# Layer-0 differential attention: query transposes moved from the tensor engine to vector-engine block transposes and a DRAM bounce

A Trainium2 kernel in raw Bass, reviewed for correctness before it was run.

## The reference

~~~python
import math
import jax, jax.numpy as jnp
from jax import lax
import numpy as np
D_MODEL = 1024
BATCH = 1
SEQ = 256
DEPTH = 2
N_A_LAYERS = DEPTH // 2
N_B_LAYERS = DEPTH - N_A_LAYERS
DIFF_HEADS = 8
DIFF_SUB_DIM = D_MODEL // (2 * DIFF_HEADS)
DIFF_V_DIM = 2 * DIFF_SUB_DIM
SWA_Q_HEADS = 16
SWA_KV_HEADS = 2
SWA_HEAD_DIM = D_MODEL // SWA_Q_HEADS
SWA_GROUP = SWA_Q_HEADS // SWA_KV_HEADS
SWA_KV_WIDTH = SWA_KV_HEADS * SWA_HEAD_DIM
WINDOW = 128
BLOCK = 128
D_FF = 2816
ROPE_THETA = 500000.0
ROT_DIM = SWA_HEAD_DIM // 4
NORM_EPS = 1e-5
kernel_name = "yoco_diffattn_swa_sink_macaron"
def rms_norm(x, g):
    xf = x.astype(jnp.float32)
    y = xf * lax.rsqrt(jnp.mean(xf * xf, axis=-1, keepdims=True) + NORM_EPS)
    return (y * g.astype(jnp.float32)).astype(x.dtype)
def rope_tables(positions):
    inv_freq = ROPE_THETA ** (-jnp.arange(0, ROT_DIM, 2, dtype=jnp.float32) / ROT_DIM)
    ang = positions.astype(jnp.float32)[..., None] * inv_freq
    return jnp.cos(ang), jnp.sin(ang)
def apply_partial_rope(x, cos, sin):
    half = cos.shape[-1]
    rot = 2 * half
    bshape = cos.shape[:2] + (1,) * (x.ndim - 3) + (half,)
    c = cos.reshape(bshape).astype(x.dtype)
    s = sin.reshape(bshape).astype(x.dtype)
    x1 = x[..., :half]
    x2 = x[..., half:rot]
    return jnp.concatenate([x1 * c - x2 * s, x2 * c + x1 * s, x[..., rot:]], axis=-1)
def swiglu(x, w_gate, w_up, w_down):
    return (jax.nn.silu(x @ w_gate) * (x @ w_up)) @ w_down
def diff_attention(u, w_qkv, w_o, lq1, lk1, lq2, lk2, g_sub, cos, sin, lambda_init):
    B, S, _ = u.shape
    nblk = S // BLOCK
    qkv = u @ w_qkv
    q, k, v = jnp.split(qkv, [D_MODEL, 2 * D_MODEL], axis=-1)
    q = apply_partial_rope(q.reshape(B, S, DIFF_HEADS, 2, DIFF_SUB_DIM), cos, sin)
    k = apply_partial_rope(k.reshape(B, S, DIFF_HEADS, 2, DIFF_SUB_DIM), cos, sin)
    v = v.reshape(B, S, DIFF_HEADS, DIFF_V_DIM)
    f32 = jnp.float32
    lam = (jnp.exp(jnp.sum(lq1.astype(f32) * lk1.astype(f32)))
           - jnp.exp(jnp.sum(lq2.astype(f32) * lk2.astype(f32))) + lambda_init)
    scale = DIFF_SUB_DIM ** -0.5
    q_blocks = q.reshape(B, nblk, BLOCK, DIFF_HEADS, 2, DIFF_SUB_DIM).transpose(1, 0, 2, 3, 4, 5)
    key_idx = jnp.arange(S)
    def one_block(args):
        q_blk, blk = args
        s = jnp.einsum('bqhcd,bkhcd->bhcqk', q_blk, k).astype(f32) * scale
        q_idx = blk * BLOCK + jnp.arange(BLOCK)
        causal = key_idx[None, :] <= q_idx[:, None]
        p = jax.nn.softmax(jnp.where(causal, s, -jnp.inf), axis=-1)
        a = p[:, :, 0] - lam * p[:, :, 1]
        return jnp.einsum('bhqk,bkhe->bqhe', a.astype(v.dtype), v)
    o = lax.map(one_block, (q_blocks, jnp.arange(nblk)))
    o = o.transpose(1, 0, 2, 3, 4).reshape(B, S, DIFF_HEADS, DIFF_V_DIM)
    o = rms_norm(o, g_sub) * (1.0 - lambda_init)
    return o.reshape(B, S, D_MODEL) @ w_o
def banded(t):
    B, S = t.shape[:2]
    tb = t.reshape(B, S // BLOCK, BLOCK, SWA_KV_HEADS, SWA_HEAD_DIM)
    prev = jnp.concatenate([jnp.zeros_like(tb[:, :1]), tb[:, :-1]], axis=1)
    return jnp.concatenate([prev, tb], axis=2)
def shared_kv(h, g_kv, w_k, b_k, w_v, b_v, cos, sin):
    B, S, _ = h.shape
    u = rms_norm(h, g_kv)
    k = apply_partial_rope((u @ w_k + b_k).reshape(B, S, SWA_KV_HEADS, SWA_HEAD_DIM), cos, sin)
    v = (u @ w_v + b_v).reshape(B, S, SWA_KV_HEADS, SWA_HEAD_DIM)
    return banded(k), banded(v)
def band_mask(nblk):
    i = jnp.arange(BLOCK)[:, None]
    j = jnp.arange(2 * BLOCK)[None, :]
    dist = i + BLOCK - j
    in_win = (dist >= 0) & (dist < WINDOW)
    has_prev = (jnp.arange(nblk) > 0)[:, None, None]
    return in_win[None] & (has_prev | (j >= BLOCK)[None])
def swa_sink_attention(u, w_q, b_q, sinks, w_o, b_o, k_band, v_band, cos, sin):
    B, S, _ = u.shape
    nblk = S // BLOCK
    q = apply_partial_rope((u @ w_q + b_q).reshape(B, S, SWA_Q_HEADS, SWA_HEAD_DIM), cos, sin)
    q = q.reshape(B, nblk, BLOCK, SWA_KV_HEADS, SWA_GROUP, SWA_HEAD_DIM)
    f32 = jnp.float32
    s = jnp.einsum('bnqhgd,bnkhd->bnhgqk', q, k_band).astype(f32) * (SWA_HEAD_DIM ** -0.5)
    mask = band_mask(nblk)[None, :, None, None]
    s = jnp.where(mask, s, -jnp.inf)
    sink = sinks.astype(f32).reshape(1, 1, SWA_KV_HEADS, SWA_GROUP, 1, 1)
    m = jnp.maximum(jnp.max(s, axis=-1, keepdims=True), sink)
    p = jnp.exp(s - m)
    p = p / (jnp.sum(p, axis=-1, keepdims=True) + jnp.exp(sink - m))
    o = jnp.einsum('bnhgqk,bnkhd->bnqhgd', p.astype(v_band.dtype), v_band)
    return o.reshape(B, S, D_MODEL) @ w_o + b_o
def setup_inputs(seed: int = 0) -> dict:
    key = jax.random.key(seed)
    ks = iter(jax.random.split(key, 40))
    f32 = jnp.float32
    def dense(shape, fan_in):
        return jax.random.normal(next(ks), shape, f32) * (fan_in ** -0.5)
    def gain(shape):
        return 1.0 + 0.02 * jax.random.normal(next(ks), shape, f32)
    def small(shape, s):
        return s * jax.random.normal(next(ks), shape, f32)
    x = jax.random.normal(next(ks), (BATCH, SEQ, D_MODEL), f32)
    offsets = jax.random.randint(next(ks), (BATCH, 1), 0, 4096, dtype=jnp.int32)
    positions = jnp.arange(SEQ, dtype=jnp.int32)[None, :] + offsets
    return {
        "x": x,
        "positions": positions,
        "ln_ffn1": gain((DEPTH, D_MODEL)),
        "ffn1_w_gate": dense((DEPTH, D_MODEL, D_FF), D_MODEL),
        "ffn1_w_up": dense((DEPTH, D_MODEL, D_FF), D_MODEL),
        "ffn1_w_down": dense((DEPTH, D_FF, D_MODEL), D_FF),
        "ln_mix": gain((DEPTH, D_MODEL)),
        "ln_ffn2": gain((DEPTH, D_MODEL)),
        "ffn2_w_gate": dense((DEPTH, D_MODEL, D_FF), D_MODEL),
        "ffn2_w_up": dense((DEPTH, D_MODEL, D_FF), D_MODEL),
        "ffn2_w_down": dense((DEPTH, D_FF, D_MODEL), D_FF),
        "a_w_qkv": dense((N_A_LAYERS, D_MODEL, 3 * D_MODEL), D_MODEL),
        "a_w_o": dense((N_A_LAYERS, D_MODEL, D_MODEL), D_MODEL),
        "a_lambda_q1": small((N_A_LAYERS, DIFF_SUB_DIM), 0.1),
        "a_lambda_k1": small((N_A_LAYERS, DIFF_SUB_DIM), 0.1),
        "a_lambda_q2": small((N_A_LAYERS, DIFF_SUB_DIM), 0.1),
        "a_lambda_k2": small((N_A_LAYERS, DIFF_SUB_DIM), 0.1),
        "a_subln": gain((N_A_LAYERS, DIFF_V_DIM)),
        "b_w_q": dense((N_B_LAYERS, D_MODEL, D_MODEL), D_MODEL),
        "b_b_q": small((N_B_LAYERS, D_MODEL), 0.02),
        "b_sinks": small((N_B_LAYERS, SWA_Q_HEADS), 0.5),
        "b_w_o": dense((N_B_LAYERS, D_MODEL, D_MODEL), D_MODEL),
        "b_b_o": small((N_B_LAYERS, D_MODEL), 0.02),
        "kv_norm": gain((D_MODEL,)),
        "kv_w_k": dense((D_MODEL, SWA_KV_WIDTH), D_MODEL),
        "kv_b_k": small((SWA_KV_WIDTH,), 0.02),
        "kv_w_v": dense((D_MODEL, SWA_KV_WIDTH), D_MODEL),
        "kv_b_v": small((SWA_KV_WIDTH,), 0.02),
        "final_norm": gain((D_MODEL,)),
    }
def reference(x, positions, ln_ffn1, ffn1_w_gate, ffn1_w_up, ffn1_w_down, ln_mix, ln_ffn2,
              ffn2_w_gate, ffn2_w_up, ffn2_w_down, a_w_qkv, a_w_o, a_lambda_q1, a_lambda_k1,
              a_lambda_q2, a_lambda_k2, a_subln, b_w_q, b_b_q, b_sinks, b_w_o, b_b_o,
              kv_norm, kv_w_k, kv_b_k, kv_w_v, kv_b_v, final_norm):
    cos, sin = rope_tables(positions)
    h = x
    k_band = None
    v_band = None
    for layer in range(DEPTH):
        h = h + 0.5 * swiglu(rms_norm(h, ln_ffn1[layer]), ffn1_w_gate[layer],
                             ffn1_w_up[layer], ffn1_w_down[layer])
        u = rms_norm(h, ln_mix[layer])
        if layer < N_A_LAYERS:
            a = layer
            lambda_init = 0.8 - 0.6 * math.exp(-0.3 * layer)
            h = h + diff_attention(u, a_w_qkv[a], a_w_o[a], a_lambda_q1[a], a_lambda_k1[a],
                                   a_lambda_q2[a], a_lambda_k2[a], a_subln[a], cos, sin,
                                   lambda_init)
        else:
            b = layer - N_A_LAYERS
            h = h + swa_sink_attention(u, b_w_q[b], b_b_q[b], b_sinks[b], b_w_o[b], b_b_o[b],
                                       k_band, v_band, cos, sin)
        h = h + 0.5 * swiglu(rms_norm(h, ln_ffn2[layer]), ffn2_w_gate[layer],
                             ffn2_w_up[layer], ffn2_w_down[layer])
        if layer == N_A_LAYERS - 1:
            k_band, v_band = shared_kv(h, kv_norm, kv_w_k, kv_b_k, kv_w_v, kv_b_v, cos, sin)
    return rms_norm(h, final_norm)
_drawn_inputs = setup_inputs
def setup_inputs(seed=0):
    import zlib
    import numpy as np
    out = dict(_drawn_inputs(seed))
    spreads = {}
    factors = {'ln_ffn1': 4.238,
     'ln_ffn2': 6.343,
     'a_subln': 4.293,
     'b_b_q': 8.0,
     'b_sinks': 28.689,
     'b_b_o': 31.84,
     'kv_norm': 8.0,
     'kv_b_k': 59.708,
     'kv_b_v': 35.688,
     'final_norm': 7.506}
    for name, (base, spread) in spreads.items():
        noise = np.random.default_rng([zlib.crc32(name.encode()), seed]).standard_normal(out[name].shape)
        drawn = base * np.exp(spread * noise) if base else spread * noise
        out[name] = __import__('jax').numpy.asarray(drawn.astype(out[name].dtype))
    for name, factor in factors.items():
        out[name] = (out[name] * factor).astype(out[name].dtype)
    return out
~~~

## The kernel before

This version passed the check below.

Parts that the change does not touch are left out, as marked.

~~~python
import math
from contextlib import ExitStack
import numpy as np
import concourse.bass as bass
from concourse import mybir
F32 = mybir.dt.float32
F32R = mybir.dt.float32r
BF16 = mybir.dt.bfloat16
I32 = mybir.dt.int32
ALU = mybir.AluOpType
ACT = mybir.ActivationFunctionType
AX = mybir.AxisListType
P = 128
D = 1024
SEQ = 256
FF = 2816
KT = D // P
NPOS = SEQ // P
BANK = 512
UNIT = 2048
UNITS_HELD = 4
CH = 256
N_CHUNK = FF // CH
FT = FF // P
GU_UNITS = 2 * N_CHUNK
DN_UNITS = FT // 2
FFN_UNITS = GU_UNITS + DN_UNITS
H_BLOCKS = N_CHUNK // 2
H_READS = 4
HEADS = 8
HD = 64
ROT = 16
KVW = 128
EPS = 1e-5
THETA = 500000.0
LAMBDA_INIT = 0.8 - 0.6 * math.exp(-0.3 * 0)
SCALE = HD ** -0.5
MASKED = -3.0e38
U_FFN1_0 = 0
U_QKV = U_FFN1_0 + FFN_UNITS
U_WO_A = U_QKV + 12
U_FFN2_0 = U_WO_A + 4
U_KV = U_FFN2_0 + FFN_UNITS
U_FFN1_1 = U_KV + 1
U_WQ = U_FFN1_1 + FFN_UNITS
U_WO_B = U_WQ + 4
U_FFN2_1 = U_WO_B + 4
N_UNITS = U_FFN2_1 + FFN_UNITS
VECS = ["ln_mix_0", "ln_ffn2_0", "kv_norm", "ln_ffn1_1", "ln_mix_1", "b_b_q",
        "b_b_o", "ln_ffn2_1", "final_norm"]
VEC_RING = 3
# ... lines 52 to 80 left out
def trunk(nc, a, out):
    with ExitStack() as ctx:
        def sb(name, shape, dt=F32):
            return ctx.enter_context(nc.sbuf_tensor(name, shape, dt))
        def sem(name):
            return ctx.enter_context(nc.semaphore(name))
# ... lines 87 to 91 left out
        with nc.sbuf_tensor("att_1", [P, FT * SEQ], F32) as att_1:
            pass
        hT_hi = sb("hT_hi", [P, FT, SEQ], F32R)
        with nc.sbuf_tensor("att_2", [P, FT * SEQ], F32) as att_2:
# ... lines 96 to 142 left out
        a_mix = shared[:, 0:1024].rearrange("p (r n) -> p r n", r=2)
        lams = vec[:, 2, 0:4 * HD].rearrange("p (i d) -> p i d", i=4)
        lamp = vec[:, 2, 4 * HD:6 * HD].rearrange("p (i d) -> p i d", i=2)
        q_a = att_1[:, 0:2 * D].rearrange("p (t n) -> p t n", t=NPOS)
        k_a = att_1[:, 2 * D:4 * D].rearrange("p (t n) -> p t n", t=NPOS)
        v_a = att_2[:, 0:2 * D].rearrange("p (t n) -> p t n", t=NPOS)
        first_rows = shared[0:KT, 0:P]
        first = shared[:, P:P + KT]
        turned = [silu[:, pos, :, :].rearrange("p j n -> p (j n)") for pos in range(NPOS)]
        bounce = nc.dram_tensor("h_bounce", (NPOS, P, BANK), F32).ap()
        landed = [xn[:, pos, 0:BANK] for pos in range(NPOS)]
        qT = att_2[:, 2 * D:4 * D].rearrange("p (k s) -> p k s", k=HEADS)
        kT_a = [f[:, 4 * D:5 * D].rearrange("p (k s) -> p k s", k=HEADS // 2) for f in (att_1, att_2)]
        pT = att_1[:, 0:2 * D].rearrange("p (r n) -> p r n", r=2)
        kv_xn = [h[:, :, :].rearrange("p a n -> p (a n)"), att_1[:, 2 * KT * SEQ:2 * KT * SEQ + D]]
        probs = [silu[:, :, :, :].rearrange("p a b n -> p (a b n)"),
                 h[:, :, :].rearrange("p a n -> p (a n)")]
        bank = [ctx.enter_context(nc.psum_tensor(f"bank{b}", [P, BANK], F32)) for b in range(8)]
        s_x = [sem(f"s_x{i}") for i in range(NPOS)]
        s_pos = sem("s_pos")
        s_small = sem("s_small")
        s_raw = [sem(f"s_raw{i}") for i in range(UNITS_HELD)]
        s_part = [sem(f"s_part{i}") for i in range(2)]
        s_part_hi = sem("s_part_hi")
        s_part_lo = sem("s_part_lo")
# ... lines 168 to 177 left out
        s_mask = sem("s_mask")
        s_fold = sem("s_fold")
        s_trig = sem("s_trig")
        s_table = sem("s_table")
        s_lamd = sem("s_lamd")
        s_lame = sem("s_lame")
        s_res = sem("s_res")
        s_silu = sem("s_silu")
        s_turned = [sem(f"s_turned{i}") for i in range(NPOS)]
        s_bounced = [sem(f"s_bounced{i}") for i in range(NPOS)]
        s_hT = [sem(f"s_hT{i}") for i in range(NPOS)]
        s_hT_lo = [sem(f"s_hT_lo{i}") for i in range(NPOS)]
        s_hipart = sem("s_hipart")
        s_ss = sem("s_ss")
        s_rstd = sem("s_rstd")
        s_xn = sem("s_xn")
        s_dve = sem("s_dve")
        s_pool = sem("s_pool")
        s_rope = sem("s_rope")
        s_negm = sem("s_negm")
        s_mix = sem("s_mix")
        s_earg = sem("s_earg")
        s_esink = sem("s_esink")
        s_oss = sem("s_oss")
        s_orstd = sem("s_orstd")
# ... lines 203 to 209 left out
        def slot(u):
            return u % UNITS_HELD
        def own(pos):
            return slice(P * pos, P * (pos + 1))
        def per_bank(pos):
# ... lines 215 to 221 left out
        ROUNDS = rounds(0) + rounds(1)
        NORMS = ["ln_ffn1_0", "ln_mix_0", "ln_ffn2_0", "kv_norm", "ln_ffn1_1", "ln_mix_1", "ln_ffn2_1",
# ... lines 224 to 236 left out
            return 4 + 2 * pos, 5 + 2 * pos
        def x_parts(name):
            return (hT_hi, hT_lo) if name == "kv_norm" else (xT_hi, xT_lo)
        def w_parts(u):
            if u == U_KV:
                return [f[:, KT:2 * KT, :].rearrange("p k s -> p (k s)") for f in (hT_hi, hT_lo)]
            return [f[:, slot(u), :] for f in (w_hi, w_lo)]
        def half_no(pos, j):
            return NPOS * pos + j + 1
        ROTATED = {"q_a": 0, "k_a": 2 * NPOS, "q_b": 4 * NPOS}
        def rotated(what, pos, j):
            return ROTATED[what] + half_no(pos, j)
        def qk_bank(which, pos, j):
            return acc(1, j) if (which, pos) == (1, 1) else 4 + 2 * (pos if which == 0 else 0) + j
        def o_bank(pos, j):
            return ((acc(0, 0), acc(1, 1)), (4, 6))[pos][j]
        def silu_of(pos, j, g):
            if (pos, g) == (1, N_CHUNK // 2):
                return silu[:, 0, 1, :]
            return silu[:, pos, j, :]
        def block_no(f, g):
            return H_BLOCKS * f + g + 1
        def vec_of(name):
            n = VECS.index(name)
            return n % VEC_RING, 16 * (n // VEC_RING + 1)
        filled = {}
        FILLED_PER_TURN = 2
        taken = {}
        def in_sbuf(eng, key):
            b, n = taken[key]
            eng.wait_ge(s_read[b], n)
        LOOP_TURNS = 3
        TABLES = 5
        def part_of(view, u, i):
            return view[:, u, UNIT // 2 * i:UNIT // 2 * (i + 1)]
        @block.tensor
        def _(pe):
            uses = [0] * 8
            count = [0]
            def take(b, turn=None):
# ... lines 277 to 280 left out
                uses[b] += 1
            def fill(mm, key):
                mm.then_inc(s_filled, 1)
                count[0] += 1
                filled[key] = count[0]
# ... lines 286 to 289 left out
            def columns_pass(u, half, pos, j, key, turn=None, part=None):
# ... lines 291 to 305 left out
                if pos == 1:
                    mm.then_inc(s_used, 1)
                elif half == 1:
                    fill(mm, key)
                if half == 1:
                    note((*key, pos), b)
            def last_rows_pass(u, kt0, key):
                for j in range(2):
# ... lines 314 to 321 left out
                    note((*key, 1, j), acc(1, j))
                mm.then_inc(s_used, 1)
            def rows_pass(u, kt0, n_kt, pos, lhs_hi, lhs_lo, key):
                if pos == 0:
# ... lines 326 to 340 left out
                if pos == 1:
                    mm.then_inc(s_used, 1)
                elif kt == n_kt - 1:
                    fill(mm, key)
# ... lines 345 to 347 left out
            def transposes(srcs, b, key, turn=None):
# ... lines 349 to 352 left out
                note(key, b)
            def tiles(view, j):
                return [view[:, BANK * j + P * i:BANK * j + P * (i + 1)] for i in range(4)]
            def x_transposes(name, pos):
# ... lines 357 to 436 left out
            def kv_pass(pos):
# ... lines 438 to 443 left out
                for kt in range(KT):
                    cols = slice(w * kt, w * (kt + 1))
                    for i, (xs, ws) in enumerate(((hT_hi, hi), (hT_hi, lo), (hT_lo, hi))):
                        mm = nc.tensor.matmul(bank[acc(pos, 1)][:, 0:w], xs[:, kt, own(pos)], ws[:, cols],
                                              start=(kt == 0 and i == 0), stop=(kt == KT - 1 and i == 2))
                if pos == 0:
                    mm.then_inc(s_used, 1)
                else:
                    fill(mm, ("kv",))
            def scores(layer, pos, r):
                if layer == 1 and pos == 1 and r == 2:
                    in_sbuf(pe, ("qT_b", 1, 1))
                n, keys = per_bank(pos), P * (pos + 1)
                mask = mask_a if layer == 0 else mask_b
                mask = mask[:, 1 - pos:2, :].rearrange("p b k -> p (b k)").unsqueeze(1).to_broadcast([P, n, keys])
                for b in pair(r):
                    take(b)
                    nc.tensor.matmul(bank[b][:, :].rearrange("p (n k) -> p n k", n=n), identb[:, :], mask,
                                     start=True, stop=False, skip_group_check=True)
                for i in range(n):
                    head = n * r + i
                    for c, b in enumerate(pair(r)):
                        rows = slice(HD * c, HD * (c + 1))
                        kT = kT_a[head // 4][rows, head % 4, 0:keys] if layer == 0 else kT_b[rows, head // 4, 0:keys]
                        mm = nc.tensor.matmul(bank[b][:, keys * i:keys * (i + 1)], qT[rows, head, own(pos)], kT,
                                              start=False, stop=(i == n - 1), skip_group_check=True)
                        if i == n - 1:
                            fill(mm, ("scores", layer, pos, r, c))
                            note(("scores", layer, pos, r, c), b)
            def p_transposes(layer, pos, r):
                n, nk = per_bank(pos), pos + 1
                if layer == 0:
                    pe.wait_ge(s_mix, round_no(pos, r) + 1)
                    transposes(tiles(a_mix[:, r % 2, :], 0), pair(r)[1], ("pT", 0, pos, r, 1))
                    return
                in_sbuf(pe, ("scores", 1, pos, r, 1))
                view = probs[r % 2].rearrange("p (i c k q) -> p i c k q", i=n, c=2, k=nk)
                for c, b in enumerate(pair(r)):
                    transposes([view[:, i, c, k, :] for i in range(n) for k in range(nk)], b,
                               ("pT", 1, pos, r, c))
            def values(layer, pos, r):
                n, nk = per_bank(pos), pos + 1
                for c in (1,) if layer == 0 else (0, 1):
                    in_sbuf(pe, ("pT", layer, pos, r, c))
                if layer == 0 and r % (rounds(pos) // 2) == 0:
                    in_sbuf(pe, ("qkv", 2, 2 * r // rounds(pos), pos))
                for i in range(n):
                    head = n * r + i
                    j = head // 4
                    if head % 4 == 0:
                        take(acc(pos, j))
                    for c in range(1 if layer == 0 else 2):
                        for k in range(nk):
                            if layer == 0:
                                lhsT = pT[:, r % 2, P * (nk * i + k):P * (nk * i + k + 1)]
                                v = v_a[:, k, KVW * head:KVW * (head + 1)]
                                o = bank[acc(pos, j)][:, KVW * (head % 4):KVW * (head % 4 + 1)]
                            else:
                                lhsT = pT[:, r % 2, BANK * c + P * (nk * i + k):BANK * c + P * (nk * i + k + 1)]
                                v = kvb[:, k, KVW + HD * j:KVW + HD * (j + 1)]
                                at = HD * (2 * (head % 4) + c)
                                o = bank[acc(pos, j)][:, at:at + HD]
                            mm = nc.tensor.matmul(o, lhsT, v, start=(k == 0), stop=(k == nk - 1))
                    if head % 4 == 3:
                        fill(mm, ("o", layer, pos, j))
                        note(("o", layer, pos, j), acc(pos, j))
            def o_transposes(layer, pos, j):
                if layer == 0:
                    pe.wait_ge(s_on, half_no(pos, j))
                else:
                    in_sbuf(pe, ("o", 1, pos, j))
                transposes(tiles(xn[:, pos, :], j), o_bank(pos, j), ("oT", layer, pos, j))
            def attend(layer, u_wo, next_name):
                def wo(i, pos):
                    if i % 2 == 0:
                        in_sbuf(pe, ("oT", layer, pos, i // 2))
                    rows_pass(u_wo + i, 2 * i, KT, pos, xT_hi, xT_lo, ("wo", layer))
                o_transposes(layer, 0, 0)
# ... lines 522 to 547 left out
            def q_transposes(pos, j, b):
                pe.wait_ge(s_rope, rotated("q_b", pos, j))
                transposes(tiles(xn[:, pos, :], j), b, ("qT_b", pos, j))
            def warm(n):
                for _ in range(n):
                    nc.tensor.transpose(bank[3][:, 0:P], ident[:, :], ident[:, :])
            pe.wait_ge(s_ident, 2)
            warm(6)
            pe.wait_ge(s_first_rows, 16)
            fill(nc.tensor.transpose(bank[2][:, 0:KT], first_rows, ident[0:KT, 0:KT]), ("first",))
            warm(3)
            for pos in range(NPOS):
                pe.wait_ge(s_x[pos], 16)
                for j, b in enumerate(x_banks("ln_ffn1_0", pos)):
                    transposes(tiles(x[:, pos, :], j), b, ("xT", "ln_ffn1_0", pos, j))
                warm((18, 2)[pos])
            ffn(0, U_FFN1_0, "ln_ffn1_0", "ln_mix_0")
            def qk_transposes(which, pos):
                for j in range(2):
                    pe.wait_ge(s_rope, rotated(("q_a", "k_a")[which], pos, j))
                    transposes(tiles((q_a, k_a)[which][:, pos, :], j), qk_bank(which, pos, j),
                               ("qkT", which, pos, j))
            def qk_ready(pos):
                for which in range(2):
                    for j in range(2):
                        in_sbuf(pe, ("qkT", which, pos, j))
            x_ready("ln_mix_0", 0)
            for part in range(3):
                u0 = U_QKV + 4 * part
                for pos in range(NPOS):
                    for i in range(4):
                        if part == 0 and pos == 0 and i == 3:
                            x_transposes("ln_mix_0", 1)
                        if part == 0 and pos == 1 and i == 0:
                            x_ready("ln_mix_0", 1)
                        if (part, pos, i) == (2, 1, 3):
                            columns_pass(u0 + i, 1, pos, 1, ("qkv", part, 1), part=0)
                            p_transposes(0, 1, 0)
                            columns_pass(u0 + i, 1, pos, 1, ("qkv", part, 1), part=1)
                        else:
                            columns_pass(u0 + i, i % 2, pos, i // 2, ("qkv", part, i // 2))
                        if (part, pos, i) == (1, 0, 3):
                            qk_transposes(0, 0)
                        if (part, pos, i) == (1, 1, 0):
                            qk_transposes(0, 1)
                        if part < 2:
                            continue
                        if (pos, i) == (0, 0):
                            qk_transposes(1, 0)
                        if (pos, i) == (0, 1):
                            pe.wait_ge(s_mask, 4)
                            qk_ready(0)
                            scores(0, 0, 0)
                            scores(0, 0, 1)
                        if (pos, i) == (0, 2):
                            qk_transposes(1, 1)
                        if (pos, i) == (1, 0):
                            p_transposes(0, 0, 0)
                        if (pos, i) == (1, 1):
                            values(0, 0, 0)
                            p_transposes(0, 0, 1)
                            qk_ready(1)
                            scores(0, 1, 0)
                        if (pos, i) == (1, 2):
                            values(0, 0, 1)
                            scores(0, 1, 1)
            attend(0, U_WO_A, "ln_ffn2_0")
            ffn(1, U_FFN2_0, "ln_ffn2_0", "kv_norm")
# ... lines 616 to 618 left out
            for pos in range(NPOS):
                for i in range(4):
                    if pos == 0 and i == 2:
                        pe.wait_ge(s_kdup, 2)
                        transposes([kdup[:, t, g, :, :].rearrange("p e d -> p (e d)")
                                    for g in range(2) for t in range(NPOS)], 4, ("kT",))
                    if pos == 0 and i == 3:
                        x_transposes("ln_mix_1", 1)
# ... lines 627 to 631 left out
                    if (pos, i) == (1, 0):
                        in_sbuf(pe, ("kT",))
                        in_sbuf(pe, ("qT_b", 0, 0))
                        q_transposes(0, 1, 6)
                        scores(1, 0, 0)
                    if (pos, i) == (1, 1):
                        in_sbuf(pe, ("qT_b", 0, 1))
                        scores(1, 0, 1)
                    if (pos, i) == (1, 2):
# ... lines 641 to 643 left out
            p_transposes(1, 0, 1)
            in_sbuf(pe, ("qT_b", 1, 0))
            scores(1, 1, 0)
            q_transposes(1, 1, acc(1, 1))
# ... lines 648 to 652 left out
        def _(sp):
            def load(u, parts, turn=None):
                if u >= UNITS_HELD:
                    n = u - UNITS_HELD + 1
                    sp.wait_ge(s_lo, n if turn is None else turn * UNITS_HELD + n)
                for i, (dst, src) in enumerate(parts):
                    sp.dma_start(dst, src).then_inc(s_raw[slot(u)], 16)
            def h_out(f, pos, g):
                sp.wait_ge(s_turned[pos], block_no(f, g))
                sp.dma_start(bounce[pos], turned[pos]).then_inc(s_bounced[pos], 16)
            def h_in(f, pos, g):
                sp.wait_ge(s_bounced[pos], block_no(f, g) * 16)
                src = bounce[pos].rearrange("(a i) (q n) -> q i a n", a=4, q=H_READS)
                for q in range(H_READS):
                    dst = landed[pos][32 * q:32 * (q + 1), :].rearrange("p (a n) -> p a n", a=4)
                    sp.dma_start(dst, src[q]).then_inc(s_hT[pos], 16)
            def ffn(f, u0, w_gate, w_up, w_down, l, *vectors):
                gate = w_gate[l].rearrange("(k p) f -> p k f", p=P)
# ... lines 671 to 675 left out
                for u in range(2) if f == 0 else ():
                    for part in range(2):
# ... lines 678 to 680 left out
                        for i, w in enumerate((gate, up)):
                            sp.dma_start(dst[:, :, i, :], w[:, rows, 0:CH]).then_inc(full, 16)
                        if (u, part) == (0, 0):
                            load_x(1)
# ... lines 685 to 692 left out
                if f == 0:
# ... lines 694 to 700 left out
                    unit(u0 + 11, 1, 5 * CH)
                with sp.Fori(1 if f == 0 else 0, LOOP_TURNS) as turn:
                    h_out(f, 0, turn)
                    for k in range(2):
# ... lines 705 to 719 left out
                h_out(f, 0, 4)
                down(2, 3)
                h_in(f, 0, 4)
                down(4, 5)
                h_out(f, 1, 4)
                h_in(f, 1, 4)
                down(*range(6, DN_UNITS))
            def rows(u0, n, w):
                view = w.rearrange("(k p) n -> p k n", p=P)
                for i in range(n):
                    dst = raw[:, slot(u0 + i), :].rearrange("p (k n) -> p k n", k=2)
                    load(u0 + i, [(dst[:, k, :], view[:, 2 * i + k, :]) for k in range(2)])
            def columns(u0, n_chunks, w):
                view = w.rearrange("(k p) n -> p k n", p=P)
                for c in range(n_chunks):
                    for half in range(2):
                        u = u0 + 2 * c + half
                        dst = raw[:, slot(u), :].rearrange("p (k n) -> p k n", k=4)
                        load(u, [(dst[:, 2 * i:2 * i + 2, :],
                                  view[:, 4 * half + 2 * i:4 * half + 2 * i + 2, BANK * c:BANK * (c + 1)])
                                 for i in range(2)])
            def vector(name):
                src = {"ln_mix_0": a["ln_mix"][0:1],
                       "ln_ffn2_0": a["ln_ffn2"][0:1], "kv_norm": a["kv_norm"].unsqueeze(0),
                       "ln_ffn1_1": a["ln_ffn1"][1:2], "ln_mix_1": a["ln_mix"][1:2],
                       "b_b_q": a["b_b_q"][0:1], "b_b_o": a["b_b_o"][0:1],
                       "ln_ffn2_1": a["ln_ffn2"][1:2], "final_norm": a["final_norm"].unsqueeze(0)}[name]
                n = VECS.index(name)
                if n == 2:
                    sp.wait_ge(s_lamd, 1)
                elif n >= VEC_RING:
                    before = VECS[n - VEC_RING]
                    if before == "b_b_q":
                        in_sbuf(sp, ("q_b", 1, 1))
                    else:
                        sp.wait_ge(s_xn, xn_count(before, 1))
                sp.dma_start(vec[:, n % VEC_RING, :], src.to_broadcast([P, D])).then_inc(s_vec[n % VEC_RING], 16)
            def load_x(pos):
                sp.dma_start(x[:, pos, :], a["x"][0, own(pos), :]).then_inc(s_x[pos], 16)
            load_x(0)
            ffn(0, U_FFN1_0, a["ffn1_w_gate"], a["ffn1_w_up"], a["ffn1_w_down"], 0, "ln_mix_0", "ln_ffn2_0", "kv_norm")
            columns(U_QKV, 6, a["a_w_qkv"][0])
            rows(U_WO_A, 4, a["a_w_o"][0])
            vector("ln_ffn1_1")
            ffn(1, U_FFN2_0, a["ffn2_w_gate"], a["ffn2_w_up"], a["ffn2_w_down"], 0, "ln_mix_1")
            dst = raw[:, slot(U_KV), :].rearrange("p (k g c) -> p k g c", k=KT, g=2)
            load(U_KV, [(dst[:, :, i, :], a[w].rearrange("(k p) n -> p k n", p=P))
                        for i, w in enumerate(("kv_w_k", "kv_w_v"))])
            ffn(2, U_FFN1_1, a["ffn1_w_gate"], a["ffn1_w_up"], a["ffn1_w_down"], 1, "b_b_q", "b_b_o")
            columns(U_WQ, 2, a["b_w_q"][0])
            rows(U_WO_B, 4, a["b_w_o"][0])
            vector("ln_ffn2_1")
            ffn(3, U_FFN2_1, a["ffn2_w_gate"], a["ffn2_w_up"], a["ffn2_w_down"], 1, "final_norm")
            sp.wait_ge(s_xn, xn_count("final_norm", 0))
            sp.dma_start(out[0, own(0), :], xn[:, 0, :]).then_inc(s_out, 16)
            for j in range(2):
                cols = slice(BANK * j, BANK * (j + 1))
                sp.wait_ge(s_xn, xn_count("final_norm", 1) + j)
                sp.dma_start(out[0, own(1), cols], xn[:, 1, cols]).then_inc(s_out, 16)
            sp.wait_ge(s_out, 16 * 3)
        @block.gpsimd
        def _(pool):
# ... lines 782 to 799 left out
            for pos in range(NPOS):
                pool.dma_start(pos_i[:, pos:pos + 1], a["positions"][0, own(pos)].unsqueeze(1)).then_inc(s_pos, 16)
            for i, name in enumerate(("a_lambda_q1", "a_lambda_k1", "a_lambda_q2", "a_lambda_k2")):
                pool.dma_start(lams[:, i, :], a[name][0:1].to_broadcast([P, HD])).then_inc(s_small, 16)
# ... lines 804 to 825 left out
            NEAREST = 1.5 * 2.0 ** 23
# ... lines 827 to 833 left out
            PI = 3.1415925
# ... lines 835 to 856 left out
            def rope(view, n, pos):
# ... lines 858 to 860 left out
                if t.last("rope"):
                    pool.wait_ge(s_rope, t.last("rope"))
                nc.gpsimd.tensor_tensor(straight, view[:, :, 0:ROT], c, ALU.mult).then_inc(s_pool, 1)
                t.next("pool")
# ... lines 865 to 875 left out
            for which, view in enumerate((q_a, k_a)):
                for pos in range(NPOS):
                    for j in range(2):
                        in_sbuf(pool, ("qkv", which, j, pos))
                        cols = slice(BANK * j, BANK * (j + 1))
                        rope(view[:, pos, cols].rearrange("p (g d) -> p g d", d=HD), HEADS, pos).then_inc(s_rope, 1)
                        t.next("rope")
            def sub_norm_scale(pos, j):
# ... lines 884 to 905 left out
            for pos in range(NPOS):
                for j in range(2):
                    in_sbuf(pool, ("q_b", j, pos))
                    cols = slice(BANK * j, BANK * (j + 1))
                    rope(xn[:, pos, cols].rearrange("p (g d) -> p g d", d=HD), HEADS, pos).then_inc(s_rope, 1)
                    t.next("rope")
            norm_scale(0)
# ... lines 913 to 920 left out
        def _(act):
# ... lines 922 to 945 left out
            def hi_part(dst, b, key, n_tiles=4, turn=None):
                act.wait_ge(s_filled, filled[key] if turn is None else turn * FILLED_PER_TURN + filled[key])
                src = bank[b][:, 0:P * n_tiles].rearrange("p (k s) -> p k s", k=n_tiles)
                nc.scalar.activation(dst, src, ACT.Copy).then_inc(s_hipart, 1)
            def x_hi(name, pos):
                for j, b in enumerate(x_banks(name, pos)):
                    hi_part(x_parts(name)[0][:, 4 * j:4 * j + 4, own(pos)], b, ("xT", name, pos, j))
            def ffn(f, u0, name, aside=None):
# ... lines 954 to 962 left out
                def h_hi(pos, g, turn=0):
                    act.wait_ge(s_hT[pos], (block_no(f, g) + turn) * 16 * H_READS)
                    nc.scalar.activation(hT_hi[:, bass.ds((g + turn) * 4, 4), own(pos)].rearrange("p t (q s) -> p t q s", q=4),
                                         landed[pos].rearrange("p (q t s) -> p t q s", q=4, t=4),
# ... lines 967 to 1032 left out
            def exps(layer, pos, r):
# ... lines 1034 to 1036 left out
                for c, b in enumerate(pair(r)):
                    for i in range(n):
                        head = n * r + i
                        ins = nc.scalar.activation(p[:, i, c, :], bank[b][:, keys * i:keys * (i + 1)], ACT.Exp,
                                                   bias=negm[:, pos, head, c:c + 1], scale=SCALE,
                                                   accum_out=den[:, pos, head, c:c + 1])
                    ins.then_inc(s_read[b], 1)
            def p_transposed(layer, pos, r):
# ... lines 1045 to 1051 left out
            def first_hi(pos, j):
                in_sbuf(act, ("xT", "ln_ffn1_0", pos, j))
                nc.scalar.activation(xT_hi[:, 4 * j:4 * j + 4, own(pos)],
                                     xn[:, pos, BANK * j:BANK * (j + 1)].rearrange("p (k s) -> p k s", k=4),
                                     ACT.Copy).then_inc(s_hipart, 1)
# ... lines 1057 to 1073 left out
                nc.scalar.activation(lame[:, :], lamd[:, :], ACT.Exp).then_inc(s_lame, 1)
            ffn(0, U_FFN1_0, "ln_ffn1_0", tables)
            boundary(("down", 0), U_QKV, "ln_mix_0")
            def projection(part, pos, j, dst):
                if part == 0:
                    act.wait_ge(s_rstd, rstd_count("ln_mix_0", pos))
                scale = rstd[:, pos:pos + 1]
                if pos == 0:
                    ins = copy_bank(dst, acc(0, j), s_filled, filled["qkv", part, j], scale)
                else:
                    ins = copy_bank(dst, acc(1, j), s_used, U_QKV + 4 * part + 2 * j + 2, scale)
                ins.then_inc(s_read[acc(pos, j)], 1)
            def qk_transposed(which, pos):
                for j in range(2):
                    dst = qT[:, 4 * j:4 * j + 4, own(pos)] if which == 0 else kT_a[j][:, :, own(pos)]
                    transposed(dst, qk_bank(which, pos, j), ("qkT", which, pos, j))
            u_v = U_QKV + 8
            projection(0, 0, 0, q_a[:, 0, 0:BANK])
            x_hi("ln_mix_0", 1)
            projection(0, 0, 1, q_a[:, 0, BANK:D])
            split(U_QKV + 4)
            split(U_QKV + 5)
            projection(0, 1, 0, q_a[:, 1, 0:BANK])
            split(U_QKV + 6)
            split(U_QKV + 7)
            projection(0, 1, 1, q_a[:, 1, BANK:D])
            projection(1, 0, 0, k_a[:, 0, 0:BANK])
            projection(1, 0, 1, k_a[:, 0, BANK:D])
            qk_transposed(0, 0)
            split(u_v)
            qk_transposed(0, 1)
            split(u_v + 1)
            projection(1, 1, 0, k_a[:, 1, 0:BANK])
            split(u_v + 2)
            split(u_v + 3)
            projection(1, 1, 1, k_a[:, 1, BANK:D])
            qk_transposed(1, 0)
            projection(2, 0, 0, v_a[:, 0, 0:BANK])
            exps(0, 0, 0)
            qk_transposed(1, 1)
            projection(2, 0, 1, v_a[:, 0, BANK:D])
            exps(0, 0, 1)
            split(U_WO_A)
            p_transposed(0, 0, 0)
            projection(2, 1, 0, v_a[:, 1, 0:BANK])
            p_transposed(0, 0, 1)
            split(U_WO_A + 1)
            exps(0, 1, 0)
            def o_squares(pos, j):
                in_sbuf(act, ("o", 0, pos, j))
                junk_free()
                t.next("oss")
                for head in range(4 * j, 4 * j + 4):
                    ins = nc.scalar.activation(junk[:, KVW * head:KVW * (head + 1)],
                                               xn[:, pos, KVW * head:KVW * (head + 1)], ACT.Square,
                                               accum_out=oss[:, pos, head:head + 1])
                ins.then_inc(s_oss, 1)
            def sink_exp(pos, j):
# ... lines 1132 to 1134 left out
            def o_hi(layer, pos, j):
                hi_part(xT_hi[:, 4 * j:4 * j + 4, own(pos)], o_bank(pos, j), ("oT", layer, pos, j))
            def next_phase(layer, u_next, name):
                square(0, ("wo", layer))
# ... lines 1139 to 1214 left out
        def _(dve):
# ... lines 1216 to 1225 left out
            def lo_part(dst, hi, b, n_tiles=4):
                dve.wait_ge(s_hipart, t.next("hipart"))
                src = bank[b][:, 0:P * n_tiles].rearrange("p (k s) -> p k s", k=n_tiles)
                nc.vector.tensor_tensor(dst, src, hi.bitcast(F32), ALU.subtract).then_inc(s_read[b], 1)
            def x_lo(name, pos):
                hi, lo = x_parts(name)
# ... lines 1232 to 1264 left out
            def ffn(f, u0, name):
                def mul(pos, j, g=0):
                    dve.wait_ge(s_silu, t.next("silu"))
                    b = acc(pos, j)
                    nc.vector.scalar_tensor_tensor(out=h[:, pos, CH * j:CH * (j + 1)], in0=bank[b][:, CH:2 * CH],
# ... lines 1270 to 1418 left out
            def first_gained(pos, j):
                b = x_banks("ln_ffn1_0", pos)[j]
                dve.wait_ge(s_filled, filled["xT", "ln_ffn1_0", pos, j])
                nc.vector.tensor_tensor(xn[:, pos, BANK * j:BANK * (j + 1)].rearrange("p (k s) -> p k s", k=4),
                                        bank[b][:, :].rearrange("p (k s) -> p k s", k=4),
                                        first[:, 4 * j:4 * j + 4].unsqueeze(2).to_broadcast([P, 4, P]),
                                        ALU.mult).then_inc(s_read[b], 1)
            def first_lo(pos, j):
                dve.wait_ge(s_hipart, t.next("hipart"))
                tile = slice(4 * j, 4 * j + 4)
                nc.vector.tensor_tensor(xT_lo[:, tile, own(pos)],
                                        xn[:, pos, BANK * j:BANK * (j + 1)].rearrange("p (k s) -> p k s", k=4),
                                        xT_hi[:, tile, own(pos)].bitcast(F32), ALU.subtract).then_inc(s_first_lo, 1)
            def split_part(u, i):
                dve.wait_ge((s_part_hi, s_hi)[i], u + 1)
                nc.vector.tensor_tensor(part_of(w_lo, u, i), part_of(raw, u, i), part_of(w_hi, u, i).bitcast(F32),
                                        ALU.subtract).then_inc((s_part_lo, s_lo)[i], 1)
            dve.wait_ge(s_filled, filled["first",])
            nc.vector.tensor_copy(first, bank[2][:, 0:KT]).then_inc(s_first, 1)
            dve.wait_ge(s_first, 1)
            first_gained(0, 0)
# ... lines 1440 to 1442 left out
            split_part(0, 0)
            first_gained(1, 0)
            first_gained(1, 1)
            first_lo(1, 0)
            split_part(0, 1)
            first_lo(1, 1)
            split_part(1, 0)
            split_part(1, 1)
            split(2)
            ffn(0, U_FFN1_0, "ln_ffn1_0")
            boundary(("down", 0), U_QKV - 1, U_QKV, "ln_mix_0")
            dve.wait_ge(s_table, TABLES)
            x_lo("ln_mix_0", 1)
            for i in range(4, 12):
                split(U_QKV + i)
            maxima(0, 0, 0)
            maxima(0, 0, 1)
            combine(0, 0)
            combine(0, 1)
            split(U_WO_A)
            maxima(0, 1, 0)
            output(0, 0, 0)
            split(U_WO_A + 1)
            combine(1, 0)
            output(0, 0, 1)
            maxima(0, 1, 1)
            sub_norm(0, 0)
# ... lines 1470 to 1571 left out
_INS = ["x", "positions", "ln_ffn1", "ffn1_w_gate", "ffn1_w_up", "ffn1_w_down", "ln_mix", "ln_ffn2",
# ... lines 1573 to 1575 left out
def kernel(**inputs):
# ... lines 1577 to 1580 left out
    for name in _INS:
        arr = np.ascontiguousarray(inputs[name])
        arrays[f"in_{name}"] = arr
        args[name] = nc.dram_tensor(f"in_{name}", arr.shape, mybir.dt.from_np(arr.dtype), kind="ExternalInput").ap()
    out = nc.dram_tensor("out_h", (1, SEQ, D), F32, kind="ExternalOutput").ap()
# ... lines 1586 to 1589 left out
~~~

## The change

The queries of the first attention layer no longer take tensor-engine transposes and scalar-engine copies out of PSUM. The vector engine transposes 32x32 blocks of the rotated queries into idle FFN buffers. The sync queue writes these to DRAM and reads them back with the partition blocks rearranged, so each half lands with the head feature on partitions. Scores then read the queries as a stride-4 stationary operand, and the freed tensor and scalar time goes to the QKV projection.

~~~diff
--- before.py
+++ after.py
@@ -151,8 +151,13 @@
         turned = [silu[:, pos, :, :].rearrange("p j n -> p (j n)") for pos in range(NPOS)]
         bounce = nc.dram_tensor("h_bounce", (NPOS, P, BANK), F32).ap()
         landed = [xn[:, pos, 0:BANK] for pos in range(NPOS)]
         qT = att_2[:, 2 * D:4 * D].rearrange("p (k s) -> p k s", k=HEADS)
+        q_turned = [[silu[:, j, :, :].rearrange("p b n -> p (b n)") for j in range(2)],
+                    [h[:, j, :] for j in range(2)]]
+        q_bounce = nc.dram_tensor("q_bounce", (NPOS, 2, P, BANK), F32).ap()
+        q_landed = [[att_2[:, 2 * D + BANK * (2 * pos + j):2 * D + BANK * (2 * pos + j + 1)] for j in range(2)]
+                    for pos in range(NPOS)]
         kT_a = [f[:, 4 * D:5 * D].rearrange("p (k s) -> p k s", k=HEADS // 2) for f in (att_1, att_2)]
         pT = att_1[:, 0:2 * D].rearrange("p (r n) -> p r n", r=2)
         kv_xn = [h[:, :, :].rearrange("p a n -> p (a n)"), att_1[:, 2 * KT * SEQ:2 * KT * SEQ + D]]
         probs = [silu[:, :, :, :].rearrange("p a b n -> p (a b n)"),
@@ -186,8 +191,11 @@
         s_turned = [sem(f"s_turned{i}") for i in range(NPOS)]
         s_bounced = [sem(f"s_bounced{i}") for i in range(NPOS)]
         s_hT = [sem(f"s_hT{i}") for i in range(NPOS)]
         s_hT_lo = [sem(f"s_hT_lo{i}") for i in range(NPOS)]
+        s_q_turned = [sem(f"s_q_turned{i}") for i in range(NPOS)]
+        s_q_bounced = [[sem(f"s_q_bounced{i}{j}") for j in range(2)] for i in range(NPOS)]
+        s_qT = [sem(f"s_qT{i}") for i in range(NPOS)]
         s_hipart = sem("s_hipart")
         s_ss = sem("s_ss")
         s_rstd = sem("s_rstd")
         s_xn = sem("s_xn")
@@ -245,10 +253,10 @@
             return NPOS * pos + j + 1
         ROTATED = {"q_a": 0, "k_a": 2 * NPOS, "q_b": 4 * NPOS}
         def rotated(what, pos, j):
             return ROTATED[what] + half_no(pos, j)
-        def qk_bank(which, pos, j):
-            return acc(1, j) if (which, pos) == (1, 1) else 4 + 2 * (pos if which == 0 else 0) + j
+        def qk_bank(pos, j):
+            return acc(1, j) if pos == 1 else 4 + j
         def o_bank(pos, j):
             return ((acc(0, 0), acc(1, 1)), (4, 6))[pos][j]
         def silu_of(pos, j, g):
             if (pos, g) == (1, N_CHUNK // 2):
@@ -464,9 +472,13 @@
                     head = n * r + i
                     for c, b in enumerate(pair(r)):
                         rows = slice(HD * c, HD * (c + 1))
                         kT = kT_a[head // 4][rows, head % 4, 0:keys] if layer == 0 else kT_b[rows, head // 4, 0:keys]
-                        mm = nc.tensor.matmul(bank[b][:, keys * i:keys * (i + 1)], qT[rows, head, own(pos)], kT,
+                        if layer == 0:
+                            q = q_landed[pos][head // 4][rows, :].rearrange("p (m t) -> p t m", t=4)[:, head % 4, :]
+                        else:
+                            q = qT[rows, head, own(pos)]
+                        mm = nc.tensor.matmul(bank[b][:, keys * i:keys * (i + 1)], q, kT,
                                               start=False, stop=(i == n - 1), skip_group_check=True)
                         if i == n - 1:
                             fill(mm, ("scores", layer, pos, r, c))
                             note(("scores", layer, pos, r, c), b)
@@ -561,17 +573,16 @@
                 for j, b in enumerate(x_banks("ln_ffn1_0", pos)):
                     transposes(tiles(x[:, pos, :], j), b, ("xT", "ln_ffn1_0", pos, j))
                 warm((18, 2)[pos])
             ffn(0, U_FFN1_0, "ln_ffn1_0", "ln_mix_0")
-            def qk_transposes(which, pos):
+            def k_transposes(pos):
                 for j in range(2):
-                    pe.wait_ge(s_rope, rotated(("q_a", "k_a")[which], pos, j))
-                    transposes(tiles((q_a, k_a)[which][:, pos, :], j), qk_bank(which, pos, j),
-                               ("qkT", which, pos, j))
+                    pe.wait_ge(s_rope, rotated("k_a", pos, j))
+                    transposes(tiles(k_a[:, pos, :], j), qk_bank(pos, j), ("kT", pos, j))
             def qk_ready(pos):
-                for which in range(2):
-                    for j in range(2):
-                        in_sbuf(pe, ("qkT", which, pos, j))
+                pe.wait_ge(s_qT[pos], 2 * 16 * H_READS)
+                for j in range(2):
+                    in_sbuf(pe, ("kT", pos, j))
             x_ready("ln_mix_0", 0)
             for part in range(3):
                 u0 = U_QKV + 4 * part
                 for pos in range(NPOS):
@@ -585,23 +596,19 @@
                             p_transposes(0, 1, 0)
                             columns_pass(u0 + i, 1, pos, 1, ("qkv", part, 1), part=1)
                         else:
                             columns_pass(u0 + i, i % 2, pos, i // 2, ("qkv", part, i // 2))
-                        if (part, pos, i) == (1, 0, 3):
-                            qk_transposes(0, 0)
-                        if (part, pos, i) == (1, 1, 0):
-                            qk_transposes(0, 1)
                         if part < 2:
                             continue
                         if (pos, i) == (0, 0):
-                            qk_transposes(1, 0)
+                            k_transposes(0)
                         if (pos, i) == (0, 1):
                             pe.wait_ge(s_mask, 4)
                             qk_ready(0)
                             scores(0, 0, 0)
                             scores(0, 0, 1)
                         if (pos, i) == (0, 2):
-                            qk_transposes(1, 1)
+                            k_transposes(1)
                         if (pos, i) == (1, 0):
                             p_transposes(0, 0, 0)
                         if (pos, i) == (1, 1):
                             values(0, 0, 0)
@@ -728,17 +735,42 @@
                 view = w.rearrange("(k p) n -> p k n", p=P)
                 for i in range(n):
                     dst = raw[:, slot(u0 + i), :].rearrange("p (k n) -> p k n", k=2)
                     load(u0 + i, [(dst[:, k, :], view[:, 2 * i + k, :]) for k in range(2)])
-            def columns(u0, n_chunks, w):
+            def q_out(pos, j):
+                sp.wait_ge(s_q_turned[pos], j + 1)
+                sp.dma_start(q_bounce[pos, j], q_turned[pos][j]).then_inc(s_q_bounced[pos][j], 16)
+            def q_in(pos, j):
+                sp.wait_ge(s_q_bounced[pos][j], 16)
+                src = q_bounce[pos, j].rearrange("(a i) (q n) -> q i a n", a=4, q=H_READS)
+                for q in range(H_READS):
+                    dst = q_landed[pos][j][32 * q:32 * (q + 1), :].rearrange("p (a n) -> p a n", a=4)
+                    sp.dma_start(dst, src[q]).then_inc(s_qT[pos], 16)
+            def queries_moved(loaded):
+                if loaded == 8:
+                    q_out(0, 0)
+                if loaded == 9:
+                    q_out(0, 1)
+                    q_in(0, 0)
+                if loaded == 10:
+                    q_in(0, 1)
+                if loaded == 11:
+                    q_out(1, 0)
+                if loaded == 12:
+                    q_out(1, 1)
+                    q_in(1, 0)
+                    q_in(1, 1)
+            def columns(u0, n_chunks, w, between=None):
                 view = w.rearrange("(k p) n -> p k n", p=P)
                 for c in range(n_chunks):
                     for half in range(2):
                         u = u0 + 2 * c + half
                         dst = raw[:, slot(u), :].rearrange("p (k n) -> p k n", k=4)
                         load(u, [(dst[:, 2 * i:2 * i + 2, :],
                                   view[:, 4 * half + 2 * i:4 * half + 2 * i + 2, BANK * c:BANK * (c + 1)])
                                  for i in range(2)])
+                        if between:
+                            between(u - u0 + 1)
             def vector(name):
                 src = {"ln_mix_0": a["ln_mix"][0:1],
                        "ln_ffn2_0": a["ln_ffn2"][0:1], "kv_norm": a["kv_norm"].unsqueeze(0),
                        "ln_ffn1_1": a["ln_ffn1"][1:2], "ln_mix_1": a["ln_mix"][1:2],
@@ -757,9 +789,9 @@
             def load_x(pos):
                 sp.dma_start(x[:, pos, :], a["x"][0, own(pos), :]).then_inc(s_x[pos], 16)
             load_x(0)
             ffn(0, U_FFN1_0, a["ffn1_w_gate"], a["ffn1_w_up"], a["ffn1_w_down"], 0, "ln_mix_0", "ln_ffn2_0", "kv_norm")
-            columns(U_QKV, 6, a["a_w_qkv"][0])
+            columns(U_QKV, 6, a["a_w_qkv"][0], queries_moved)
             rows(U_WO_A, 4, a["a_w_o"][0])
             vector("ln_ffn1_1")
             ffn(1, U_FFN2_0, a["ffn2_w_gate"], a["ffn2_w_up"], a["ffn2_w_down"], 0, "ln_mix_1")
             dst = raw[:, slot(U_KV), :].rearrange("p (k g c) -> p k g c", k=KT, g=2)
@@ -1082,12 +1114,11 @@
                     ins = copy_bank(dst, acc(0, j), s_filled, filled["qkv", part, j], scale)
                 else:
                     ins = copy_bank(dst, acc(1, j), s_used, U_QKV + 4 * part + 2 * j + 2, scale)
                 ins.then_inc(s_read[acc(pos, j)], 1)
-            def qk_transposed(which, pos):
+            def k_transposed(pos):
                 for j in range(2):
-                    dst = qT[:, 4 * j:4 * j + 4, own(pos)] if which == 0 else kT_a[j][:, :, own(pos)]
-                    transposed(dst, qk_bank(which, pos, j), ("qkT", which, pos, j))
+                    transposed(kT_a[j][:, :, own(pos)], qk_bank(pos, j), ("kT", pos, j))
             u_v = U_QKV + 8
             projection(0, 0, 0, q_a[:, 0, 0:BANK])
             x_hi("ln_mix_0", 1)
             projection(0, 0, 1, q_a[:, 0, BANK:D])
@@ -1098,20 +1129,18 @@
             split(U_QKV + 7)
             projection(0, 1, 1, q_a[:, 1, BANK:D])
             projection(1, 0, 0, k_a[:, 0, 0:BANK])
             projection(1, 0, 1, k_a[:, 0, BANK:D])
-            qk_transposed(0, 0)
             split(u_v)
-            qk_transposed(0, 1)
             split(u_v + 1)
             projection(1, 1, 0, k_a[:, 1, 0:BANK])
             split(u_v + 2)
             split(u_v + 3)
             projection(1, 1, 1, k_a[:, 1, BANK:D])
-            qk_transposed(1, 0)
+            k_transposed(0)
             projection(2, 0, 0, v_a[:, 0, 0:BANK])
             exps(0, 0, 0)
-            qk_transposed(1, 1)
+            k_transposed(1)
             projection(2, 0, 1, v_a[:, 0, BANK:D])
             exps(0, 0, 1)
             split(U_WO_A)
             p_transposed(0, 0, 0)
@@ -1451,11 +1480,26 @@
             split(2)
             ffn(0, U_FFN1_0, "ln_ffn1_0")
             boundary(("down", 0), U_QKV - 1, U_QKV, "ln_mix_0")
             dve.wait_ge(s_table, TABLES)
+            def queries_turned(pos, j):
+                dve.wait_ge(s_rope, rotated("q_a", pos, j))
+                nc.vector.transpose(q_turned[pos][j].rearrange("p (q s t) -> p t q s", q=4, t=4),
+                                    q_a[:, pos, BANK * j:BANK * (j + 1)].rearrange("p (t q s) -> p t q s", t=4, q=4)
+                                    ).then_inc(s_q_turned[pos], 1)
             x_lo("ln_mix_0", 1)
-            for i in range(4, 12):
-                split(U_QKV + i)
+            split(U_QKV + 4)
+            split(U_QKV + 5)
+            queries_turned(0, 0)
+            split(U_QKV + 6)
+            queries_turned(0, 1)
+            split(U_QKV + 7)
+            split(U_QKV + 8)
+            queries_turned(1, 0)
+            split(U_QKV + 9)
+            queries_turned(1, 1)
+            split(U_QKV + 10)
+            split(U_QKV + 11)
             maxima(0, 0, 0)
             maxima(0, 0, 1)
             combine(0, 0)
             combine(0, 1)
~~~

## The check

The check is the build for the chip, then a run in the instruction-level simulator with its race detector on. The run must end, and the outputs must be finite and agree with the reference within bounds. The ways it can end:

A. it passes
B. a data race: two accesses to the same memory (SBUF, PSUM or DRAM) that nothing orders, a PSUM bank conflict among them
C. a semaphore race: a wait that different increments can meet, or an increment or clear that is not ordered with a wait and can change what the wait sees
D. deadlock or hang: instructions wait on each other for ever, whether the build finds the cycle, the simulator stops, or the run times out
E. NaN or inf turns up in an output or on the way
F. wrong values: finite, but they differ from the reference by more than the check allows
G. a read of memory that was never written or still holds another tile's data, or an access out of bounds
H. the build refuses the kernel: no space, an operand or instruction that the hardware rules do not allow, or a check of the builder such as low-precision accumulation
I. the chip stops the program with an error

## The review, before the run

**Layout.** `queries_turned` stores Q[32a+s, t, 32q+i] at partition 32a+i, column 128q+4s+t. `q_in` moves bounce[32a+i, 128q+n] to landed[32q+i, 128a+n]. The landed column is therefore 128a+4s+t = 4m+t, with m = 32a+s. `rearrange("p (m t) -> p t m", t=4)[:, head % 4, :]` picks exactly that, and `rows` still selects the component. This is correct.

**Counts.**
- `s_qT[pos]` gets 2 halves × 4 reads × 16 = 128, and PE waits for `2 * 16 * H_READS` = 128, the full total.
- `s_q_turned[pos]` reaches 1 and then 2 in vector order.
- `s_q_bounced` has its own semaphore per (pos, j).
- The `s_rope` thresholds are 1..4 for q_a and 5..8 for k_a, unchanged.

**Deadlock.**
- SP blocks at `q_out(0, 0)` after unit 7 is issued. The vector engine needs only units up to 5 to reach `queries_turned(0, 0)`.
- `q_out(0, 1)` follows unit 8, and its producer needs unit 6.
- `q_out(1, 0)` follows unit 10, and its producer needs unit 8.
- `q_out(1, 1)` follows unit 11, and its producer needs unit 9.
- The rope steps depend only on part-0 projections. No cycle was found.

**PSUM.** `qk_bank` for keys gives the same banks as before, 4+j and acc(1, j). `("kT", pos, j)` does not collide with layer 1's `("kT",)`.

**Landing area.** `q_landed` tiles the old `qT` range, four times 512 columns. The earlier `hT_lo` reads precede it through PE, projection, rope, vector engine and SP. `v_a` and `kT_a` do not overlap it.

**q_a.** `pT` overwrites `q_a`, but only after `combine` on the vector engine, which follows all four transposes in that queue.

**Staging for pos 0.** `q_turned[0]` is `silu`, which is also `probs[0]`. `exps(0, 0, 0)` overwrites it after `scores(0, 0, 0)`. PE has by then waited for `s_qT[0]`, and SP issued those reads only after `s_q_bounced[0][j]`. The two `q_out(0, j)` reads are finished, so this is ordered.

**Staging for pos 1, the place that deserves the least trust.** `q_turned[1]` is `[h[:, j, :] for j in range(2)]`, and `probs[1]` is all of `h`. The DMAs `q_out(1, 0)` and `q_out(1, 1)` read `h`. The next writer is ACT in `exps(0, 0, 1)`, since r % 2 = 1. The head of `exps` is not shown, but layer 1 uses `probs[r % 2]` and the function is shared.

What ACT has waited for by then:
- `scores(0, 0, 1)`, gated by `qk_ready(0)`, which covers `s_qT[0]` only.
- The row maxima. These follow `queries_turned(1, 1)` on the vector engine and so order the write of `h`, but not the DMA's read of it.
- `projection(2, 0, 1)`, which needs unit 11. SP issued that load before `q_out(1, 1)`, and it carries no completion of `q_out(1, 0)`.

Completion of the pos-1 reads is seen only by SP, through `s_q_bounced[1][j]`. It travels on by two routes:
- `s_qT[1]` reaches PE at `qk_ready(1)`. PE has already done `p_transposes(0, 0, 1)` by then, which needs `combine(0, 1)` and hence `exps(0, 0, 1)`.
- The U_WO_A loads reach ACT at `split(U_WO_A)`, the line after `exps(0, 0, 1)`.

Both come too late, so nothing orders the two DMA reads of `h` before ACT's write. The Trainium skill page "DMA: Bandwidth & Descriptors" says the completion semaphore is the ordering an author has; queue position is no substitute.

In time the gap is probably wide. Two splits and two rounds of maxima follow the last transpose, while each bounce write is only 256 KB. The values would then come out right, but a detector that follows semaphore order should report the pair.

**Remaining doubts.** The transpose writes its output at step 4, and the stationary operand is read at step 4. Both are plain access patterns with dim 0 as partitions. Numerics are unchanged fp32 copies, and every landed byte is written before it is read.

Chances: A 0.13, B 0.78, C 0.01, D 0.02, E 0.01, F 0.02, G 0.01, H 0.02, I 0.00.

Forecast: B

## The result

The version failed with a data race.

~~~text
RaceCondition: Single-core race (core 0)
WRITE(h) without proper synchronization with prior op READ(h) that updates s_q_bounced11 to 16, but this WRITE only waited on s_q_bounced11 >= 0. The prior op is SDMA packets on HWDGE queue of SP (qSPDynamicHW) engines 0,1,2,3,4,5,6,7,8,9,10,11,12,13,14,15 (#160 on engine 0).
Prior Instruction I-4331 :  SP DMACopy wait:S[s_q_turned1]>=2 out=[dt.float32@q_bounce_set+196608:[[512, 128], [1, 512]]] in=[dt.float32@h_set+512:[[1024, 128], [1, 512]]] queue=qSPDynamicHW mode=Copy oob_is_err=True cce_op=AluOpType.bypass single_packet=False ant_dge_precooked=True  update:S[s_q_bounced11]+=16
Current Instruction I-5459 : ACT Activation out=[dt.float32@h_set+512:[[1024, 128], [1, 128]], dt.float32@den_set+12:[[32, 128], [1, 1]]] in=[dt.float32@bank6_set+256:[[512, 128], [1, 128]], dt.float32@negm_set+12:[[32, 128], [1, 1]], 0.125, 0] func=ActivationFunctionType.Exp 
~~~

## The repair

A later version passed the same check. Against the failing version:

~~~diff
--- before.py
+++ after.py
@@ -1135,18 +1135,20 @@
             projection(1, 1, 0, k_a[:, 1, 0:BANK])
             split(u_v + 2)
             split(u_v + 3)
             projection(1, 1, 1, k_a[:, 1, BANK:D])
             k_transposed(0)
             projection(2, 0, 0, v_a[:, 0, 0:BANK])
             exps(0, 0, 0)
             k_transposed(1)
             projection(2, 0, 1, v_a[:, 0, BANK:D])
+            for j in range(2):
+                act.wait_ge(s_q_bounced[1][j], 16)
             exps(0, 0, 1)
             split(U_WO_A)
             p_transposed(0, 0, 0)
             projection(2, 1, 0, v_a[:, 1, 0:BANK])
             p_transposed(0, 0, 1)
             split(U_WO_A + 1)
             exps(0, 1, 0)
             def o_squares(pos, j):
                 in_sbuf(act, ("o", 0, pos, j))
~~~

## Why

**The fault.** The change gives `h` a second use in the layer-0 attention. `q_turned[1]` is `[h[:, j, :] for j in range(2)]`, and `probs[1]` is the whole of `h`. The DMA `q_out(1, 1)` reads `h[:, 1, :]` and ACT later writes the same columns in `exps(0, 0, 1)`. No semaphore carries the DMA's completion to ACT before that write.

**Reading the message.**
- The prior op writes `q_bounce_set+196608`. Each (pos, j) block is 128 × 512 = 65536 elements, and 3 × 65536 = 196608, so this is pos 1, j 1. It reads 512 columns from `h_set+512`, which is `h[:, 1, :]`.
- The current op is an Exp. Its `negm` and `den` offsets are 12, which is head 6, component 0, pos 0. With four heads per bank, head 6 is r = 1, i = 2. The input offset 256 in bank 6 is 128 × 2, which agrees.
- Its output at `h_set+512` is the start of the DMA's source.

So the write is the third activation of `exps(0, 0, 1)`, in the c = 0 pass.

**What ACT knows at that point.**
- The vector engine runs `queries_turned(1, 1)` before `maxima(0, 0, 1)`. That orders the write of `h` by the transpose, not the DMA's read of it.
- `scores(0, 0, 1)` comes after `qk_ready(0)`, which waits on `s_qT[0]` and the pos-0 keys, not on `s_qT[1]`.
- SP issues the load of `U_QKV + 11` before `queries_moved(12)`, so before `q_out(1, 1)`. Completion of that load says nothing about it.
- `q_in(1, 1)` makes SP wait on `s_q_bounced[1][1]`, so only SP learns that the read is finished.
- From SP the fact reaches ACT through the U_WO_A loads at `split(U_WO_A)`, the line after `exps(0, 0, 1)`. It reaches PE at `qk_ready(1)`, after `p_transposes(0, 0, 1)`. Both are too late.

This is why the tool says the write only waited on `s_q_bounced11 >= 0`.

**The repair.** The loop with `act.wait_ge(s_q_bounced[1][j], 16)` before `exps(0, 0, 1)` makes ACT wait for both bounce writes. Each of these semaphores receives one increment of 16, so the wait means that the whole read has finished. This is a cure: it adds the missing edge and does not hide the pair. It should not close a cycle, because the ACT work that `q_out(1, 1)` needs stands earlier in ACT's stream. The later version passed. The other lines of the repair diff are context.

The run shows that the read of `q_out(1, 1)` has to be ordered before the write. It does not show the same for `q_out(1, 0)`.

**What the evidence does not settle.** In the c = 0 pass, i = 0 and i = 1 write `h` at offsets 0 and 256, inside the source of `q_out(1, 0)`, before the reported write. They were not reported. SP issued `q_out(1, 0)` before the load of `U_QKV + 11` on the same queue, and ACT splits that unit earlier. The detector may credit that as an order, but the message does not say so. A repair with only the j = 1 wait, or with `split(U_WO_A)` moved before `exps(0, 0, 1)`, is not run.

## On a chip

The hazard is real on a chip: if ACT's Exp ran before `q_out(1, 1)` had read `h[:, 1, :]`, probabilities would be bounced in place of the queries of heads 4 to 7 for the second position block, and the output would be wrong without an error. By the Trainium skill, "DMA: Bandwidth & Descriptors", the ordering an author has is a DMA's completion semaphore, and nothing that ACT waits for before this write follows that of `q_out(1, 1)`. Whether the timing ever allows it is not shown: two splits and two rounds of maxima stand between, so the values may usually be right.

## The review in hindsight

The review chose the right letter and named the buffer, both instructions and the missing edge. The deciding step was to follow the completion of the DMA's read, not the transpose's write: "Completion of the pos-1 reads is seen only by SP", with both onward routes placed after `exps(0, 0, 1)`.

One claim went further than the run. The review said "nothing orders the two DMA reads of `h` before ACT's write", and that the load of unit 11 "carries no completion of `q_out(1, 0)`". The tool reported only j = 1, at the third activation, although the first two write into the source of j = 0.

The Trainium skill page "DMA: Bandwidth & Descriptors" says that when a later descriptor on one queue of one engine completes, an earlier one has finished reading. `q_out(1, 0)` and the load of unit 11 both span 128 partitions, so they plausibly use the same 16 engines. For a write after a read that can be enough, and the issue order in `queries_moved` shows which of the two DMAs it covers.

## What to carry to other kernels

When an idle buffer becomes the source of a DMA, find its next writer and ask which of that engine's waits is reached only after the DMA's completion semaphore. An order after the instruction that filled the buffer does not cover the DMA's read, and a wait on the issuing queue helps another engine only from the first signal sent after that wait. Check each position or half by itself: here the staging in `silu` was covered by `qk_ready(0)`, while the staging in `h[:, 1, :]` was one line short of being covered.
